# A change to a kernel

A Trainium2 kernel in raw Bass. Each change is traced through the code before it is run; then its result is given, and at the end why.

## The inputs

From the reference program:

~~~python
D_MODEL = 1024
BATCH = 1
SEQ = 1024
DEPTH = 2
CHUNK = 64
HEAD_DIM = 64
MIX_WIDTH = D_MODEL
SWA_Q_HEADS = MIX_WIDTH // (2 * HEAD_DIM)
SWA_KV_HEADS = SWA_Q_HEADS // 4
SWA_GROUP = SWA_Q_HEADS // SWA_KV_HEADS
SWA_WINDOW = 128
SWA_WINDOW_CHUNKS = SWA_WINDOW // CHUNK
FOX_HEADS = MIX_WIDTH // (2 * HEAD_DIM)
SWA_WIDTH = SWA_Q_HEADS * HEAD_DIM
SWA_KV_WIDTH = SWA_KV_HEADS * HEAD_DIM
FOX_WIDTH = FOX_HEADS * HEAD_DIM
ROPE_THETA = 10000.0
RMS_EPS = 1e-6
Q_BLOCK = 128
SPLIT_SIZES = (SWA_WIDTH, SWA_KV_WIDTH, SWA_KV_WIDTH, SWA_WIDTH,
               FOX_WIDTH, FOX_WIDTH, FOX_WIDTH, FOX_HEADS, FOX_WIDTH)
IN_WIDTH = SWA_WIDTH + 2 * SWA_KV_WIDTH + SWA_WIDTH + 3 * FOX_WIDTH + FOX_HEADS + FOX_WIDTH
kernel_name = "hybrid_swa_sink_fox_parallel_heads"
_drawn_inputs = setup_inputs
def setup_inputs(seed: int = 0) -> dict:
    key = jax.random.key(seed)
    ks = jax.random.split(key, 7)
    x = jax.random.normal(ks[0], (BATCH, SEQ, D_MODEL), jnp.float32)
    w_in = jax.random.normal(ks[1], (DEPTH, D_MODEL, IN_WIDTH), jnp.float32) * D_MODEL ** -0.5
    b_f = 3.0 + 0.5 * jax.random.normal(ks[2], (DEPTH, FOX_HEADS), jnp.float32)
    sinks = 0.5 * jax.random.normal(ks[3], (DEPTH, SWA_Q_HEADS), jnp.float32)
    w_out = jax.random.normal(ks[4], (DEPTH, MIX_WIDTH, D_MODEL), jnp.float32) * MIX_WIDTH ** -0.5
    g_pre = 1.0 + 0.02 * jax.random.normal(ks[5], (DEPTH, D_MODEL), jnp.float32)
    g_post = 1.0 + 0.02 * jax.random.normal(ks[6], (DEPTH, D_MODEL), jnp.float32)
    return {"x": x, "w_in": w_in, "b_f": b_f, "sinks": sinks, "w_out": w_out,
            "g_pre": g_pre, "g_post": g_post}
def setup_inputs(seed=0):
    import zlib
    import numpy as np
    out = dict(_drawn_inputs(seed))
    spreads = {}
    factors = {'sinks': 8.0}
    for name, (base, spread) in spreads.items():
        noise = np.random.default_rng([zlib.crc32(name.encode()), seed]).standard_normal(out[name].shape)
        drawn = base * np.exp(spread * noise) if base else spread * noise
        out[name] = __import__('jax').numpy.asarray(drawn.astype(out[name].dtype))
    for name, factor in factors.items():
        out[name] = (out[name] * factor).astype(out[name].dtype)
    return out
~~~

## The kernel

This version passes the check below. Parts that the changes do not touch are left out, as marked.

~~~python
from contextlib import ExitStack
import concourse.bass as bass
import numpy as np
from concourse import mybir
P = 128
D_MODEL = 1024
SEQ = 1024
DEPTH = 2
HEAD = 64
CHUNK = 64
SWA_HEADS = 8
FOX_HEADS = 8
SWA_KV = 2
EPS = 1e-6
SCALE = HEAD ** -0.5
KT = D_MODEL // P
NB = SEQ // P
HALF = 512
TILES = 8
SWA_TILES = 4
FRESH = 1 + TILES - SWA_TILES
SLOTS = 8
# ... lines 23 to 32 left out
CHUNKS = [("K", 0), ("Q", 0), ("V", 0)]
# ... lines 34 to 39 left out
AT = {key: n for n, key in enumerate(CHUNKS)}
# ... lines 41 to 58 left out
class Unit:
    def __init__(self, layer, tile, slot):
        self.layer, self.tile, self.slot = layer, tile, slot
        self.m, self.head = divmod(slot, 2)
        self.place = tile * SLOTS + slot
        self.index = layer * TILES * SLOTS + self.place
        self.fox = tile >= SWA_TILES
# ... lines 66 to 85 left out
    def set_slot(self, a):
        return 2 * (self.place % SETS) + a
class Plan:
    def __init__(self):
        self.fill, self.use, self.units, self.turned = {}, {}, {}, {}
        self.scores_by_tile, self.steps_by_tile = {}, {}
        self.scores = self.steps = 0
        for layer in range(DEPTH):
# ... lines 94 to 102 stand in the diff
            pending = []
            for t in range(TILES):
                if t >= SWA_TILES:
# ... lines 106 to 136 left out
    def turn(self, *keys):
        for key in keys:
            self.use[key] = self.uses_now()
    def fills(self, layer, *keys):
        for key in keys:
            self.fill[(layer,) + key] = len(self.fill)
    def finish(self, u):
        for step in u.steps:
            step.use = self.uses_now()
# ... lines 146 to 166 stand in the diff
        def bank(name, n=1):
            return ctx.enter_context(nc.psum_tensor(name, [P, n * HALF], F32))
        def sem(name):
            return ctx.enter_context(nc.semaphore(name))
        trunk = nc.dram_tensor("trunk", [DEPTH - 1, SEQ, D_MODEL], F32).ap()
# ... lines 172 to 174 left out
        mixed = sb("mixed", [P, KT, SEQ])
# ... lines 176 to 179 left out
        f_w = sb("f_w", [P, KT, FSPLIT + FOX_HEADS], F32R)
        q_both = sb("q_both", [P, 2, 2, SEQ], F32R)
        k_hi = sb("k_hi", [P, 2, SEQ], F32R)
# ... lines 183 to 190 stand in the diff
        posb = sb("posb", [P, 2, SEQ])
        rope = sb("rope", [P, 2, HALF])
        stage = sb("stage", [P, HALF])
        o_tmp = sb("o_tmp", [P, 2 * P])
        ident = sb("ident", [P, P])
        ident_bf = sb("ident_bf", [P, P], BF16)
        causal = sb("causal", [P, P], BF16)
# ... lines 198 to 215 stand in the diff
        pre_loaded = sem("pre_loaded")
        post_loaded = sem("post_loaded")
# ... lines 218 to 226 left out
        f_split = sem("f_split")
        squared = sem("squared")
# ... lines 229 to 235 stand in the diff
        proj_free = sem("proj_free")
        kq_hi = sem("kq_hi")
# ... lines 238 to 247 left out
        turn_done = sem("turn_done")
        turn_free = sem("turn_free")
        score_done = sem("score_done")
        score_free = sem("score_free")
        nmax_ready = sem("nmax_ready")
        exp_done = sem("exp_done")
        sink_done = sem("sink_done")
        den_ready = sem("den_ready")
        rden_ready = sem("rden_ready")
# ... lines 257 to 260 left out
        o_copied = sem("o_copied")
        o_summed = sem("o_summed")
# ... lines 263 to 269 stand in the diff
        SCAN_END = len(SCAN) % 2
        N_POSB = 16 * (1 + 2 * (TILES - SWA_TILES))
        def filled(layer, kind, t, h=0):
            return plan.fill[layer, kind, t, h] + 1
        def number(layer, chunk):
            return layer * NCH + AT[chunk]
        def used(g):
            layer, n = divmod(g, NCH)
            kind, t = CHUNKS[n]
# ... lines 279 to 285 stand in the diff
            sorted((k for k in plan.fill if k[1] in "KQ"), key=plan.fill.get))}
        rotations = [k for k in kq_rank if k[2] < SWA_TILES]
        last_turn = {u.index: u.steps[-1].use + 1 for u in plan.units.values()}
        def norm_at_layer(layer, i):
            return layer * NB + i + 1
# ... lines 291 to 296 stand in the diff
            return 16 * (2 * phase + i // 4 + 1)
        def head_of(t, head):
            return t + SWA_TILES * head
        def probs_before(u, which=""):
            fox = u.layer * (TILES - SWA_TILES) * SLOTS + max(u.place - SWA_TILES * SLOTS, 0)
# ... lines 302 to 308 left out
        def _(sp):
            def broadcast(dst, row, n, done):
                sp.dma_start(dst, row.broadcast_to([P, n])).then_inc(done, 16)
            def weights(layer, n):
                g = layer * NCH + n
                if g >= 2:
                    sp.wait_ge(w_split, g - 1)
                sp.dma_start(w_raw[:, g % 2], w_chunks[layer, n]).then_inc(w_loaded[g % 2], 16)
            def load_rows(layer, i):
                src = trunk[layer - 1] if layer else x
                sp.dma_start(x_row[i % 4], src[i * P:(i + 1) * P]).then_inc(x_loaded[i % 4], 16)
            def residual_rows(layer, i):
                if i >= 4:
                    sp.wait_ge(x_stored[i % 4], 16 * (2 * layer + 1))
                    if layer + 1 < DEPTH:
                        sp.wait_ge(xn_ready, norm_at_layer(layer + 1, i - 4))
                load_rows(layer, i)
            def store_rows(layer, i):
                sp.wait_ge(x_ready, layer * NB + i + 1)
# ... lines 328 to 335 stand in the diff
            weights(0, 0)
            sp.dma_start(posb[:], rotary).then_inc(posb_loaded, 16)
            sp.dma_start(stage[:, 0:P], causal_in).then_inc(consts_loaded, 16)
            sp.dma_start(window[:], window_in).then_inc(consts_loaded, 16)
            sp.dma_start(sink_c[:], sinks.rearrange("(o l) h -> o l h", o=1).broadcast_to(
                [P, DEPTH, SWA_HEADS])).then_inc(consts_loaded, 16)
            sp.dma_start(bf_c[:], b_f).then_inc(consts_loaded, 16)
            sp.dma_start(f_raw[:], w_gates[0]).then_inc(f_loaded, 16)
            weights(0, 1)
            for i in range(4, NB):
                sp.wait_ge(xn_ready, i - 3)
# ... lines 347 to 349 left out
            for layer in range(DEPTH):
                more = layer + 1 < DEPTH
                for n in range(4, NCH):
                    if n == AT["K", SWA_TILES]:
                        sp.wait_ge(c_summed, (layer + 1) * len(SCAN))
                        sp.dma_start(c_dram[layer], forget[SCAN_END]).then_inc(c_stored, 16)
                        if more:
                            sp.wait_ge(f_split, layer + 1)
                            sp.dma_start(f_raw[:], w_gates[layer + 1]).then_inc(f_loaded, 16)
                    for t in range(SWA_TILES, TILES):
                        if n == AT["K", t] + 3:
                            sp.wait_ge(c_stored, 16 * (layer + 1))
                            sp.wait_ge(score_free, plan.scores_by_tile[layer, t - 1])
# ... lines 363 to 395 stand in the diff
        def _(pool):
            pool.memset(half_c[:], -0.5).then_inc(consts_set, 1)
# ... lines 398 to 420 left out
            def forget_sums(layer, j0, j1):
                for j in range(j0, j1):
                    d = SCAN[j]
                    src, dst = forget[j % 2], forget[1 - j % 2]
                    if j == 0:
                        pool.wait_ge(c_step, (layer + 1) * N_C)
                    else:
                        pool.wait_ge(c_summed, layer * len(SCAN) + j)
# ... lines 429 to 445 stand in the diff
                for n in range(2, AT["O", 0]):
                    split(layer * NCH + n)
# ... lines 448 to 452 left out
                split(layer * NCH + AT["O", 1])
                for j in range(2 * KT):
# ... lines 455 to 469 stand in the diff
                if use >= 2:
                    pe.wait_ge(turn_free, use - 1)
                return turn[use % 2]
            def four_turns(use, src):
# ... lines 474 to 477 left out
                mm.then_inc(turn_done, 1)
# ... lines 479 to 497 left out
            def forget_logits(layer, h):
                pe.wait_ge(f_split, layer + 1)
                pe.wait_ge(turn_free, plan.use["norm", layer, 4 * h + 3, 1] + 1)
                b = take_proj_bank(plan.fill[layer, "F", 0, h])
                cols = slice(h * HALF, (h + 1) * HALF)
                for k in range(KT):
                    nc.tensor.matmul(b[0:FSPLIT + FOX_HEADS, :], f_w[:, k, :],
                                     act_hi[:, k, cols], start=(k == 0), stop=False,
                                     skip_group_check=True)
                for k in range(KT):
                    mm = nc.tensor.matmul(b[0:FOX_HEADS, :], f_w[:, k, 0:FOX_HEADS],
                                          act_lo[:, k, cols], start=False, stop=(k == KT - 1),
                                          skip_group_check=True)
                mm.then_inc(proj_done, 1)
            def project(layer, kind, t, h, k0=0, k1=KT):
# ... lines 513 to 537 left out
                    pe.wait_ge(proj_free, filled(u.layer, "Q", u.tile, 1))
                    if u.fox:
                        pe.wait_ge(proj_free, filled(u.layer, "K", u.tile, 1))
# ... lines 541 to 569 left out
            def multiply_values(u, i):
                o, step = mix[u.index % 2], u.steps[i]
                first, last = i == 0, i == len(u.steps) - 1
# ... lines 573 to 596 left out
            def slot_fill(layer, t, slot, i0, i1):
                for i in range(i0, i1):
                    if KSTEPS * slot + i < len(fill_steps(t)):
                        step = fill_steps(t)[KSTEPS * slot + i]
# ... lines 601 to 622 stand in the diff
                        for h in range(2):
                            start_unit(pending[0])
# ... lines 625 to 652 left out
                for j in range(2, 2 * KT):
# ... lines 654 to 656 left out
                    if layer + 1 < DEPTH and j in NORM_TURN_AT:
                        norm_turns(layer + 1, NORM_TURN_AT[j])
# ... lines 659 to 680 stand in the diff
                    act.wait_ge(turn_done, use + 1)
                    nc.scalar.activation(act_hi[:, 4 * g:4 * g + 4, i * P:(i + 1) * P],
                                         turn[use % 2][:].rearrange("p (k s) -> p k s", k=4),
                                         ACT.Copy).then_inc(h_hi, 1)
# ... lines 685 to 689 left out
            def swap_halves(layer, kind, t, h):
                n = rotations.index((layer, kind, t, h))
                act.wait_ge(proj_done, filled(layer, kind, t, h))
                if kind == "K" and h == 0 and layer:
                    act.wait_ge(turn_done, plan.use["O", layer - 1, 2 * KT - 1] + 1)
                if n:
                    act.wait_ge(rope_sum, n)
                b = proj[plan.fill[layer, kind, t, h] % 2]
                for q in range(4):
                    mv = nc.scalar.activation(rope[32 * q:32 * q + 32, 1],
                                              b[32 * (q ^ 1):32 * (q ^ 1) + 32, :], ACT.Copy)
                mv.then_inc(rope_swapped, 1)
            def round_half(layer, kind, t, h):
# ... lines 703 to 708 left out
                if t < SWA_TILES:
                    act.wait_ge(rope_sum, rotations.index((layer, kind, t, h)) + 1)
                    src = rope[:, 0]
                else:
                    act.wait_ge(proj_done, filled(layer, kind, t, h))
                    src = proj[plan.fill[layer, kind, t, h] % 2][:]
# ... lines 715 to 756 left out
            def normalise_first(u):
                if u.fox:
# ... lines 759 to 761 left out
                    nc.scalar.activation(row, row, ACT.Copy,
                                         scale=rden[:, s:s + 1]).then_inc(first_ready, 1)
# ... lines 764 to 783 left out
            def round_weights(g):
                s = g % 2
                act.wait_ge(w_loaded[s], 16 * (g // 2 + 1))
                act.wait_ge(proj_done, used(g - 2))
                nc.scalar.activation(w_hi[:, s], w_raw[:, s], ACT.Copy).then_inc(w_hi_act, 1)
            def fills_done(layer, t, slot):
                for kind, tt, h in finished_fills(t, slot):
# ... lines 791 to 794 left out
                    elif kind == "Q":
                        round_half(layer, kind, tt, h)
            def rotated_fills(layer, t, slot):
# ... lines 798 to 819 stand in the diff
                swap_halves(layer, "Q", 0, 1)
                round_half(layer, "Q", 0, 1)
                value_hi(layer, 0, 0)
                pending = []
                for t in range(TILES):
# ... lines 825 to 835 left out
                    for slot in range(SLOTS):
# ... lines 837 to 844 left out
                            probs_hi(old, 2, 3)
                        if pending:
# ... lines 847 to 856 stand in the diff
                                mixed_hi(layer, ts, h)
                        pending.append(plan.units[layer, t, slot])
# ... lines 859 to 866 stand in the diff
                for j in range(2, 2 * KT):
# ... lines 868 to 912 stand in the diff
                                                   gain_pre, ALU.mult, ALU.mult).then_inc(xn_ready, 1)
            def norm_lo(layer, i):
                rows = slice(i * P, (i + 1) * P)
                for g in range(2):
                    use = plan.use["norm", layer, i, g]
                    ks = slice(4 * g, 4 * g + 4)
                    dve.wait_ge(h_hi, 2 * (layer * NB + i) + g + 1)
                    nc.vector.tensor_tensor(act_lo[:, ks, rows],
                                            turn[use % 2][:].rearrange("p (k s) -> p k s", k=4),
                                            act_hi[:, ks, rows].bitcast(F32),
                                            ALU.subtract).then_inc(turn_free, 1)
            def forget_logits(layer, h):
                cols = slice(h * HALF, (h + 1) * HALF)
                z, minus = forget[0][:, cols], forget[1][:, cols]
                b = proj[plan.fill[layer, "F", 0, h] % 2]
                dve.wait_ge(proj_done, filled(layer, "F", 0, h))
                nc.vector.tensor_scalar(z, b[FSPLIT:FSPLIT + FOX_HEADS, :],
                                        bf_c[:, layer:layer + 1], None,
                                        ALU.add).then_inc(c_step, 1)
                dve.wait_ge(c_step, layer * N_C + h + 1)
                nc.vector.tensor_tensor(z, b[0:FOX_HEADS, :], z, ALU.add).then_inc(proj_free, 1)
                dve.wait_ge(proj_free, filled(layer, "F", 0, h))
                nc.vector.scalar_tensor_tensor(minus, z, -1.0, z, ALU.mult,
                                               ALU.min).then_inc(z_ready, 1)
# ... lines 937 to 940 left out
            def rotate(layer, kind, t, h):
# ... lines 942 to 958 left out
            def split_half(layer, kind, t, h):
                cols = slice(h * HALF, (h + 1) * HALF)
                if t < SWA_TILES:
                    src = rope[:, 0]
                else:
                    src = proj[plan.fill[layer, kind, t, h] % 2][:]
                dve.wait_ge(kq_hi, kq_rank[layer, kind, t, h] + 1)
                for head, own in enumerate(HEAD_ROWS):
                    if kind == "Q":
                        lo = nc.vector.scalar_tensor_tensor(
                            q_both[HEAD_ROWS[1 - head], t % 2, head, cols], src[own], SCALE,
                            q_both[own, t % 2, head, cols].bitcast(F32), ALU.mult, ALU.subtract)
                    else:
                        lo = nc.vector.tensor_tensor(k_lo[own, cols], src[own],
                                                     k_hi[own, head, cols].bitcast(F32), ALU.subtract)
                lo.then_inc(proj_free, 1)
# ... lines 975 to 991 left out
                nc.vector.tensor_copy(stage[:], proj[plan.fill[layer, "V", t, h] % 2][:]).then_inc(
                    proj_free, 1)
            def stage_outputs(layer, j):
                dve.wait_ge(proj_done, filled(layer, "O", j))
                if j >= 2:
                    dve.wait_ge(turn_done, plan.use["O", layer, j - 2] + 1)
                elif j == 0:
                    dve.wait_ge(proj_free, filled(layer, "Q", SWA_TILES - 1, 1))
                nc.vector.tensor_copy(rope[:, j % 2],
                                      proj[plan.fill[layer, "O", j, 0] % 2][:]).then_inc(proj_free, 1)
            def out_rows(layer, j):
                use = plan.use["O", layer, j]
                half, c = divmod(j, KT)
                dve.wait_ge(turn_done, use + 1)
                if j == 0:
# ... lines 1007 to 1015 stand in the diff
                        gate_half(layer, tt, h)
                    elif kind == "O":
# ... lines 1018 to 1029 left out
            def bias_scores(u, i0, i1):
# ... lines 1031 to 1037 left out
                if u.place >= SETS and i0 == 0:
                    dve.wait_ge(turn_done, last_turn[u.index - SETS])
                for a, j in u.chunk_order[i0:i1]:
                    s = u.set_slot(a)
                    index, c0, n = u.score_chunks[a][j]
                    dve.wait_ge(score_done, index + 1)
                    w0 = 2 * P - u.width(a)
                    bias = posb[:, u.head, c0:c0 + n] if u.fox else window[:, w0:w0 + n]
                    nc.vector.tensor_tensor_reduce(prob[:, s, c0:c0 + n], score[index % 2][:, 0:n],
# ... lines 1047 to 1059 stand in the diff
                    nc.vector.tensor_scalar(nmax[:, s:s + 1], peak[:, s, 0:1],
                                            *args).then_inc(nmax_ready, 1)
            def probs_lo(u, i0, i1):
                for step in u.steps[i0:i1]:
                    dve.wait_ge(pt_hi_done, step.index + 1)
                    s = step.index % 2
                    nc.vector.tensor_tensor(pt_lo[:, s, 0:step.width],
                                            turn[step.use % 2][:, 0:step.width],
# ... lines 1068 to 1082 stand in the diff
                    s = u.set_slot(a)
                    dve.wait_ge(rden_ready, 2 * u.index + a + 1)
                    row = prob[:, s, 0:u.width(a)]
                    nc.vector.tensor_scalar(row, row, rden[:, s:s + 1], None,
                                            ALU.mult).then_inc(prob_ready, 1)
            def sum_output(u):
                if u.tile == TILES - 2 and u.slot == 0:
                    dve.wait_ge(c_stored, 16 * (u.layer + 1))
                dve.wait_ge(o_copied, u.index + 1)
                nc.vector.tensor_tensor(mixed[u.rows, u.tile, 2 * P * u.m:2 * P * (u.m + 1)],
                                        mix[u.index % 2][u.rows, 0:2 * P],
                                        o_tmp[u.rows], ALU.add).then_inc(o_summed, 1)
# ... lines 1095 to 1103 left out
            def finish_late(layer, t, slot):
                if slot:
# ... lines 1106 to 1109 left out
                    if slot > 1:
                        for kind, tt, h in finished_fills(t, slot - 2):
                            if kind == "Q" and tt < SWA_TILES:
                                split_half(layer, kind, tt, h)
                elif t and not (t in range(SWA_TILES, TILES) and not outputs):
# ... lines 1115 to 1136 stand in the diff
                rotate(layer, "Q", 0, 1)
                split_half(layer, "Q", 0, 1)
                forget_logs(layer)
# ... lines 1140 to 1197 left out
                for j in range(3, 2 * KT):
                    stage_outputs(layer, j)
# ... lines 1200 to 1217 stand in the diff
    starts = np.cumsum([0, swa, kv, kv, swa, fox, fox, fox, FOX_HEADS])
    qa, ka, va, ga, qb, kb, vb, fb, gb = (int(s) for s in starts)
# ... lines 1220 to 1222 left out
    for kind, t in CHUNKS:
# ... lines 1224 to 1243 left out
def constants():
    half = HEAD // 2
# ... lines 1246 to 1268 left out
    args = [nc.dram_tensor(name, a.shape, mybir.dt.from_np(a.dtype), kind="ExternalInput").ap()
            for name, a in arrays.items()]
# ... lines 1271 to 1274 left out
~~~

## The check

Each version is built for the chip and then run in the instruction-level simulator with its race detector on. The run must end, and the outputs must be finite and agree with the reference within bounds. A version can fail by a data race, a semaphore race, a deadlock, NaN or inf, wrong values, a read of memory that it has not written, or a refusal by the build. The simulator fills memory that was never written with NaN and refuses most reads of bytes that still belong to an earlier tile.

## Change 1, to the kernel above

~~~diff
--- before.py
+++ after.py
@@ -94,9 +94,8 @@
             if not layer:
                 self.turn(*[("norm", 0, i, g) for i in range(4) for g in range(2)])
             self.fills(layer, ("K", 0, 0))
-            self.turn(*[("norm", layer, i, g) for i in (4, 5) for g in range(2)])
             self.fills(layer, ("Q", 0, 0))
-            self.turn(*[("norm", layer, i, g) for i in (6, 7) for g in range(2)])
+            self.turn(*[("norm", layer, i, g) for i in range(4, NB) for g in range(2)])
             self.fills(layer, ("F", 0, 0), ("K", 0, 1), ("F", 0, 1), ("Q", 0, 1), ("V", 0, 0),
                        ("V", 0, 1))
             self.turn(("V", layer, 0, 0), ("V", layer, 0, 1))
@@ -146,21 +145,13 @@
             step.index = self.steps
             self.steps += 1
         self.steps_by_tile[u.layer, u.tile] = self.steps
-NORM_TURN_AT = {10: 0, 11: 1, 14: 2, 15: 3}
-PIECE_AT = {8: ("scale", 0), 9: ("add", 0), 10: ("norm", 0),
-            12: ("scale", 2), 13: ("add", 2), 14: ("norm", 2)}
-def norm_order():
-    order = [("norm", 0, i) for i in range(NB)]
-    for layer in range(DEPTH):
-        for i in range(0, NB, 2):
-            order += [("out", layer, i), ("out", layer, i + 1)]
-            if layer + 1 < DEPTH:
-                order += [("norm", layer + 1, i), ("norm", layer + 1, i + 1)]
-    return order
+NORM_TURN_AT = {11: 0, 12: 1, 13: 2, 14: 3}
+ADD_AT = {8: 0, 9: 2}
+SQUARE_AT = {9: 0, 10: 2}
+NORM_AT = {10: 0, 11: 2}
 def hybrid_trunk(nc, x, w_chunks, w_gates, b_f, sinks, g_pre, g_post, rotary, ident_in, causal_in,
                  window_in, out):
     plan = Plan()
-    norm_at = {key: n for n, key in enumerate(norm_order())}
     with ExitStack() as ctx:
         def sb(name, shape, dt=F32):
             return ctx.enter_context(nc.sbuf_tensor(name, shape, dt))
@@ -183,8 +174,8 @@
         k_lo = sb("k_lo", [P, SEQ], F32R)
         v_sb = sb("v_sb", [P, NB, 4 * HEAD], F32R)
         prob = sb("prob", [P, 2 * SETS, SEQ])
-        x_row = [prob[:, i] for i in range(4)]
-        gain_pre, gain_post = prob[:, 4], prob[:, 5]
+        x_row = [prob[:, i] for i in (0, 1, 4, 5)]
+        gain_pre, gain_post = prob[:, 2], prob[:, 3]
         forget = [mixed[0:FOX_HEADS, TILES - 1], mixed[0:FOX_HEADS, TILES - 2]]
         pt_hi = sb("pt_hi", [P, 2, HALF], F32R)
         pt_lo = sb("pt_lo", [P, 2, HALF], F32R)
@@ -198,18 +189,22 @@
         window = sb("window", [P, 2 * P])
         sink_c = sb("sink_c", [P, DEPTH, SWA_HEADS])
         bf_c = sb("bf_c", [FOX_HEADS, DEPTH])
-        half_c = sb("half_c", [P, 1])
+        half_c = sb("half_c", [P, 4])
         peak = sb("peak", [P, 2 * SETS, 2])
         nmax = sb("nmax", [P, 2 * SETS])
         rsum = sb("rsum", [P, 2 * SETS])
         esink = sb("esink", [P, 2 * SETS])
         rden = sb("rden", [P, 2 * SETS])
-        stat = sb("stat", [P, len(norm_at), 3])
+        stat = sb("stat", [P, DEPTH * NB, 3])
+        out_sq = sb("out_sq", [P, NB, KT])
+        out_stat = sb("out_stat", [P, 2 * DEPTH, 3, 4])
         proj = [bank(f"proj{i}") for i in range(2)]
         score_banks = bank("score", 2)
         score = [score_banks[:, i * HALF:(i + 1) * HALF] for i in range(2)]
         turn = [bank(f"turn{i}") for i in range(2)]
-        mix = [bank(f"mix{i}") for i in range(2)]
+        mix_banks = bank("mix", 2)
+        mix = [mix_banks[:, i * HALF:(i + 1) * HALF] for i in range(2)]
+        ident_loaded = sem("ident_loaded")
         consts_loaded = sem("consts_loaded")
         consts_set = sem("consts_set")
         masks_set = sem("masks_set")
@@ -229,7 +224,10 @@
         ms_ready = sem("ms_ready")
         rstd_ready = sem("rstd_ready")
         xn_ready = sem("xn_ready")
-        y_scaled = sem("y_scaled")
+        out_squared = sem("out_squared")
+        out_summed = sem("out_summed")
+        out_ms_ready = sem("out_ms_ready")
+        out_rstd_ready = sem("out_rstd_ready")
         x_ready = sem("x_ready")
         h_hi = sem("h_hi")
         proj_done = sem("proj_done")
@@ -263,7 +261,7 @@
         gated = sem("gated")
         y_hi_done = sem("y_hi_done")
         y_ready = sem("y_ready")
-        N_CONST = 5
+        N_CONST = 4
         SCAN = [1 << j for j in range(10)]
         assert SCAN[-1] * 2 == SEQ
         N_C = 3
@@ -279,7 +277,7 @@
             return filled(layer, kind, t, 0 if kind == "O" else 1)
         def rounded_by_act(g):
             layer, n = divmod(g, NCH)
-            return n >= AT["O", 4] or (layer and n < 2)
+            return n >= AT["O", 2] or (layer and n < 3)
         def rounded_before(g):
             return sum(rounded_by_act(i) == rounded_by_act(g) for i in range(g))
         kq_rank = {key: n for n, key in enumerate(
@@ -291,6 +289,9 @@
         split_order = [key for slot in range(SLOTS) for key in split_slots(slot)] + [(TILES - 1, 1)]
         def split_rank(layer, t, h):
             return layer * 2 * TILES + split_order.index((t, h))
+        def gains_free(layer):
+            return max(last_turn[u.index] for u in plan.units.values()
+                       if u.layer == layer and u.set_slot(0) == 2)
         def values_of(layer, t):
             return layer * FRESH + (0 if t < SWA_TILES else t - SWA_TILES + 1)
         def x_count(phase, i):
@@ -328,8 +329,8 @@
                 dst = trunk[layer] if layer + 1 < DEPTH else out
                 sp.dma_start(dst[i * P:(i + 1) * P], x_row[i % 4]).then_inc(x_stored[i % 4], 16)
             load_rows(0, 0)
+            sp.dma_start(ident[:], ident_in).then_inc(ident_loaded, 16)
             load_rows(0, 1)
-            sp.dma_start(ident[:], ident_in).then_inc(consts_loaded, 16)
             broadcast(gain_pre, g_pre[0:1], D_MODEL, pre_loaded)
             load_rows(0, 2)
             load_rows(0, 3)
@@ -363,33 +364,30 @@
                             for h in range(2):
                                 j = 2 * (t - SWA_TILES) + h
                                 broadcast(posb[:, h], c_dram[layer, j:j + 1], SEQ, posb_loaded)
+                    if n == AT["O", 3]:
+                        sp.wait_ge(turn_done, gains_free(layer))
+                        broadcast(gain_post, g_post[layer:layer + 1], D_MODEL, post_loaded)
+                        if more:
+                            broadcast(gain_pre, g_pre[layer + 1:layer + 2], D_MODEL, pre_loaded)
                     if n == AT["O", 5]:
                         sp.wait_ge(turn_done, plan.turned[layer])
                         for i in range(4):
                             residual_rows(layer, i)
-                        broadcast(gain_post, g_post[layer:layer + 1], D_MODEL, post_loaded)
                         if more:
-                            broadcast(gain_pre, g_pre[layer + 1:layer + 2], D_MODEL, pre_loaded)
                             sp.dma_start(posb[:], rotary).then_inc(posb_loaded, 16)
+                    if n == AT["O", 13]:
+                        for i in range(4):
+                            store_rows(layer, i)
                     weights(layer, n)
+                for i in range(4, NB):
+                    residual_rows(layer, i)
                 if more:
-                    weights(layer + 1, 0)
-                for i in (0, 1):
+                    for n in range(3):
+                        weights(layer + 1, n)
+                for i in range(4, NB):
                     store_rows(layer, i)
                 if more:
-                    weights(layer + 1, 1)
-                for i in (4, 5):
-                    residual_rows(layer, i)
-                for i in (2, 3):
-                    store_rows(layer, i)
-                if more:
-                    weights(layer + 1, 2)
-                for i in (6, 7):
-                    residual_rows(layer, i)
-                if more:
                     weights(layer + 1, 3)
-                for i in range(4, NB):
-                    store_rows(layer, i)
             for i in range(4):
                 sp.wait_ge(x_stored[i], 16 * 2 * DEPTH)
         @block.gpsimd
@@ -429,17 +427,22 @@
                     pool.tensor_copy(dst[:, 0:d], src[:, 0:d])
                     pool.tensor_tensor(dst[:, d:SEQ], src[:, d:SEQ], src[:, 0:SEQ - d],
                                        ALU.add).then_inc(c_summed, 1)
-            def rstd(kind, layer, i):
-                for n in (norm_at[kind, layer, i], norm_at[kind, layer, i + 1]):
-                    pool.wait_ge(ms_ready, n + 1)
-                    pool.tensor_tensor(stat[:, n, 2:3], stat[:, n, 1:2], half_c[:],
-                                       ALU.pow).then_inc(rstd_ready, 1)
-            rstd("norm", 0, 0)
+            def rstd(layer, i):
+                n = layer * NB + i
+                pool.wait_ge(ms_ready, n // 2 + 1)
+                pool.tensor_tensor(stat[:, n:n + 2, 2], stat[:, n:n + 2, 1], half_c[:, 0:2],
+                                   ALU.pow).then_inc(rstd_ready, 1)
+            def out_rstd(layer, half):
+                n = 2 * layer + half
+                pool.wait_ge(out_ms_ready, n + 1)
+                pool.tensor_tensor(out_stat[:, n, 2], out_stat[:, n, 1], half_c[:],
+                                   ALU.pow).then_inc(out_rstd_ready, 1)
+            rstd(0, 0)
+            rstd(0, 2)
             split(0)
-            rstd("norm", 0, 2)
-            rstd("norm", 0, 4)
+            rstd(0, 4)
+            rstd(0, 6)
             split(1)
-            rstd("norm", 0, 6)
             gate_weights(0)
             for layer in range(DEPTH):
                 more = layer + 1 < DEPTH
@@ -455,15 +458,14 @@
                     g = layer * NCH + AT["O", j] + 2
                     if g < DEPTH * NCH:
                         split(g)
-                    kind, i = PIECE_AT.get(j, ("", 0))
-                    if kind == "scale":
-                        rstd("out", layer, i)
-                    if kind == "norm" and more:
-                        rstd("norm", layer + 1, i)
+                    if j == KT:
+                        out_rstd(layer, 0)
+                    if j in NORM_AT and more:
+                        rstd(layer + 1, NORM_AT[j])
+                out_rstd(layer, 1)
                 for i in (4, 6):
-                    rstd("out", layer, i)
                     if more:
-                        rstd("norm", layer + 1, i)
+                        rstd(layer + 1, i)
         @block.tensor
         def _(pe):
             def take_turn_bank(use):
@@ -601,22 +603,23 @@
                         if step:
                             kind, tt, h, k = step
                             project(layer, kind, tt, h, k, k + 1)
-            pe.wait_ge(masks_set, 2)
+            pe.wait_ge(ident_loaded, 16)
             for layer in range(DEPTH):
                 if not layer:
                     for i in range(4):
                         norm_turns(layer, i)
                 project(layer, "K", 0, 0)
+                project(layer, "Q", 0, 0)
                 norm_turns(layer, 4)
                 norm_turns(layer, 5)
-                project(layer, "Q", 0, 0)
+                forget_logits(layer, 0)
                 norm_turns(layer, 6)
                 norm_turns(layer, 7)
-                forget_logits(layer, 0)
                 project(layer, "K", 0, 1)
                 forget_logits(layer, 1)
                 project(layer, "Q", 0, 1)
                 new_values(layer, 0)
+                pe.wait_ge(masks_set, 2)
                 pending = []
                 for t in range(TILES):
                     if t >= SWA_TILES:
@@ -659,22 +662,30 @@
                 out_turns(layer, 2 * KT - 1)
         @block.scalar
         def _(act):
-            act.wait_ge(masks_set, 2)
-            def square(kind, layer, i):
+            def square(layer, i):
                 for r in (i, i + 1):
-                    n = norm_at[kind, layer, r]
-                    if kind == "norm" and layer:
+                    n = layer * NB + r
+                    if layer:
                         act.wait_ge(x_ready, (layer - 1) * NB + r + 1)
-                    elif kind == "norm":
+                    else:
                         act.wait_ge(x_loaded[r % 4], x_count(0, r))
-                    else:
-                        last = 2 * KT - 1 if r >= 4 else KT - 1
-                        act.wait_ge(turn_free, plan.use["O", layer, last] + 1)
                     if n:
                         act.wait_ge(squared, n)
-                    src = x_row[r % 4] if kind == "norm" else mixed[:, r]
-                    nc.scalar.activation(score_banks[:], src, ACT.Square,
+                    nc.scalar.activation(mix_banks[:], x_row[r % 4], ACT.Square,
                                          accum_out=stat[:, n, 0:1]).then_inc(squared, 1)
+            def square_outputs(layer, j):
+                use = plan.use["O", layer, j]
+                half, c = divmod(j, KT)
+                act.wait_ge(turn_done, use + 1)
+                if j % KT == 0:
+                    if layer or half:
+                        act.wait_ge(out_summed, 2 * layer + half)
+                for s in range(4):
+                    to = P * (4 * (j % 2) + s)
+                    sq = nc.scalar.activation(score_banks[:, to:to + P],
+                                              turn[use % 2][:, s * P:(s + 1) * P], ACT.Square,
+                                              accum_out=out_sq[:, 4 * half + s, c:c + 1])
+                sq.then_inc(out_squared, 1)
             def norm_hi(layer, i):
                 for g in range(2):
                     use = plan.use["norm", layer, i, g]
@@ -798,22 +809,28 @@
                 for kind, tt, h in finished_fills(t, slot):
                     if kind == "Q" and tt < SWA_TILES:
                         round_half(layer, kind, tt, h)
-            for i in (0, 2):
-                square("norm", 0, i)
-                norm_hi(0, i)
-                norm_hi(0, i + 1)
+            square(0, 0)
+            square(0, 2)
             for layer in range(DEPTH):
                 more = layer + 1 < DEPTH
-                for i in (4, 6):
-                    if layer == 0:
-                        square("norm", 0, i)
-                    else:
-                        square("out", layer - 1, i)
-                        square("norm", layer, i)
-                    norm_hi(layer, i)
-                    norm_hi(layer, i + 1)
-                    swap_halves(layer, "K" if i == 4 else "Q", 0, 0)
-                    round_half(layer, "K" if i == 4 else "Q", 0, 0)
+                if layer == 0:
+                    norm_hi(0, 0)
+                    norm_hi(0, 1)
+                    square(0, 4)
+                    norm_hi(0, 2)
+                    norm_hi(0, 3)
+                    swap_halves(0, "K", 0, 0)
+                else:
+                    swap_halves(layer, "K", 0, 0)
+                    square(layer, 4)
+                round_half(layer, "K", 0, 0)
+                square(layer, 6)
+                norm_hi(layer, 4)
+                norm_hi(layer, 5)
+                swap_halves(layer, "Q", 0, 0)
+                norm_hi(layer, 6)
+                norm_hi(layer, 7)
+                round_half(layer, "Q", 0, 0)
                 swap_halves(layer, "K", 0, 1)
                 round_half(layer, "K", 0, 1)
                 forget_exps(layer)
@@ -847,10 +864,10 @@
                             normalise_first(pending[-1])
                         if old:
                             probs_hi(old, 3, 4)
+                        if slot > 1:
+                            rotated_fills(layer, t, slot - 2)
                         if old:
                             copy_output(old)
-                        if slot:
-                            rotated_fills(layer, t, slot - 1)
                         fills_done(layer, t, slot)
                         if t == TILES - 1:
                             for ts, h in split_slots(slot):
@@ -859,8 +876,11 @@
                 probs_hi(pending[0], 0, 2)
                 exponentials(pending[1])
                 normalise_first(pending[1])
+                round_weights(number(layer, ("O", 2)))
                 probs_hi(pending[0], 2, 4)
                 copy_output(pending[0])
+                round_weights(number(layer, ("O", 3)))
+                square_outputs(layer, 0)
                 probs_hi(pending[1], 0, 4)
                 copy_output(pending[1])
                 mixed_hi(layer, TILES - 1, 1)
@@ -868,45 +888,46 @@
                     g = layer * NCH + AT["O", j] + 2
                     if g < DEPTH * NCH:
                         round_weights(g)
-                    kind, i = PIECE_AT.get(j, ("", 0))
-                    if kind == "scale":
-                        square("out", layer, i)
-                    if kind == "norm" and more:
-                        square("norm", layer + 1, i)
+                    square_outputs(layer, j - 1)
+                    if more and j in SQUARE_AT:
+                        square(layer + 1, SQUARE_AT[j])
                     if more and j in NORM_TURN_AT:
                         norm_hi(layer + 1, NORM_TURN_AT[j])
-            for i in (4, 6):
-                square("out", DEPTH - 1, i)
+                square_outputs(layer, 2 * KT - 1)
         @block.vector
         def _(dve):
-            dve.wait_ge(consts_loaded, 16 * N_CONST)
-            nc.vector.tensor_copy(ident_bf[:], ident[:]).then_inc(masks_set, 1)
-            nc.vector.tensor_copy(causal[:], stage[:, 0:P]).then_inc(masks_set, 1)
-            def mean_squares(kind, layer, i):
-                for n in (norm_at[kind, layer, i], norm_at[kind, layer, i + 1]):
-                    dve.wait_ge(squared, n + 1)
-                    nc.vector.tensor_scalar(stat[:, n, 1:2], stat[:, n, 0:1], 1.0 / D_MODEL, EPS,
-                                            ALU.mult, ALU.add).then_inc(ms_ready, 1)
-            def scale_rows(layer, i):
-                mean_squares("out", layer, i)
-                dve.wait_ge(post_loaded, 16 * (layer + 1))
-                for r in (i, i + 1):
-                    n = norm_at["out", layer, r]
-                    dve.wait_ge(rstd_ready, n + 1)
-                    nc.vector.scalar_tensor_tensor(mixed[:, r], mixed[:, r], stat[:, n, 2:3],
-                                                   gain_post, ALU.mult, ALU.mult).then_inc(y_scaled, 1)
+            def set_masks():
+                dve.wait_ge(ident_loaded, 16)
+                dve.wait_ge(consts_loaded, 16 * N_CONST)
+                nc.vector.tensor_copy(ident_bf[:], ident[:]).then_inc(masks_set, 1)
+                nc.vector.tensor_copy(causal[:], stage[:, 0:P]).then_inc(masks_set, 1)
+            def mean_squares(layer, i):
+                n = layer * NB + i
+                dve.wait_ge(squared, n + 2)
+                nc.vector.tensor_scalar(stat[:, n:n + 2, 1], stat[:, n:n + 2, 0], 1.0 / D_MODEL, EPS,
+                                        ALU.mult, ALU.add).then_inc(ms_ready, 1)
+            def out_mean_squares(layer, half):
+                n = 2 * layer + half
+                dve.wait_ge(out_squared, (n + 1) * KT)
+                nc.vector.tensor_reduce(out_stat[:, n, 0], out_sq[:, 4 * half:4 * half + 4],
+                                        mybir.AxisListType.X, ALU.add).then_inc(out_summed, 1)
+                dve.wait_ge(out_summed, n + 1)
+                nc.vector.tensor_scalar(out_stat[:, n, 1], out_stat[:, n, 0], 1.0 / D_MODEL, EPS,
+                                        ALU.mult, ALU.add).then_inc(out_ms_ready, 1)
             def add_rows(layer, i):
+                n = 2 * layer + i // 4
+                dve.wait_ge(out_rstd_ready, n + 1)
+                dve.wait_ge(turn_free, plan.use["O", layer, KT * (i // 4 + 1) - 1] + 1)
                 for r in (i, i + 1):
                     dve.wait_ge(x_loaded[r % 4], x_count(1 + layer, r))
-                    dve.wait_ge(y_scaled, layer * NB + r + 1)
-                    nc.vector.tensor_tensor(x_row[r % 4], x_row[r % 4], mixed[:, r],
-                                            ALU.add).then_inc(x_ready, 1)
+                    nc.vector.scalar_tensor_tensor(x_row[r % 4], mixed[:, r],
+                                                   out_stat[:, n, 2, r % 4:r % 4 + 1], x_row[r % 4],
+                                                   ALU.mult, ALU.add).then_inc(x_ready, 1)
             def norm_rows(layer, i):
-                mean_squares("norm", layer, i)
                 dve.wait_ge(pre_loaded, 16 * (layer + 1))
+                dve.wait_ge(rstd_ready, (layer * NB + i) // 2 + 1)
                 for r in (i, i + 1):
-                    n = norm_at["norm", layer, r]
-                    dve.wait_ge(rstd_ready, n + 1)
+                    n = layer * NB + r
                     if layer:
                         dve.wait_ge(x_ready, (layer - 1) * NB + r + 1)
                     nc.vector.scalar_tensor_tensor(mixed[:, r], x_row[r % 4], stat[:, n, 2:3],
@@ -1007,9 +1028,13 @@
                     dve.wait_ge(y_ready, split_rank(layer, 6, 1) + 1)
                 if j == KT:
                     dve.wait_ge(y_ready, split_rank(layer, 7, 1) + 1)
-                nc.vector.tensor_copy(mixed[:, 4 * half:4 * half + 4, c * P:(c + 1) * P],
-                                      turn[use % 2][:].rearrange("p (s d) -> p s d", s=4)
-                                      ).then_inc(turn_free, 1)
+                dve.wait_ge(out_squared, 2 * KT * layer + j + 1)
+                dve.wait_ge(post_loaded, 16 * (layer + 1))
+                gains = gain_post[:, c * P:(c + 1) * P].rearrange("p (o d) -> p o d", o=1)
+                nc.vector.tensor_tensor(mixed[:, 4 * half:4 * half + 4, c * P:(c + 1) * P],
+                                        turn[use % 2][:].rearrange("p (s d) -> p s d", s=4),
+                                        gains.broadcast_to([P, 4, P]), ALU.mult
+                                        ).then_inc(turn_free, 1)
             def fills_done(layer, t, slot):
                 for kind, tt, h in finished_fills(t, slot):
                     if kind == "G":
@@ -1047,13 +1072,17 @@
                                                    bias, 1.0, -3e38, ALU.subtract, ALU.max,
                                                    peak[:, s, j:j + 1]).then_inc(score_free, 1)
             def row_maxima(u):
+                if not u.fox:
+                    s, h = u.set_slot(0), head_of(u.tile, u.head)
+                    dve.wait_ge(score_free, u.score_chunks[1][-1][0] + 1)
+                    nc.vector.tensor_scalar(nmax[:, s:s + 2], peak[:, s:s + 2, 0],
+                                            sink_c[:, u.layer, h:h + 1], -1.0, ALU.max,
+                                            ALU.mult).then_inc(nmax_ready, 2)
+                    return
                 for a in range(2):
                     s = u.set_slot(a)
                     dve.wait_ge(score_free, u.score_chunks[a][-1][0] + 1)
-                    if not u.fox:
-                        h = head_of(u.tile, u.head)
-                        args = (sink_c[:, u.layer, h:h + 1], -1.0, ALU.max, ALU.mult)
-                    elif len(u.score_chunks[a]) > 1:
+                    if len(u.score_chunks[a]) > 1:
                         args = (peak[:, s, 1:2], -1.0, ALU.max, ALU.mult)
                     else:
                         args = (-1.0, None, ALU.mult)
@@ -1068,15 +1097,18 @@
                                             pt_hi[:, s, 0:step.width].bitcast(F32),
                                             ALU.subtract).then_inc(turn_free, 1)
             def denominators(u):
+                if not u.fox:
+                    s, count = u.set_slot(0), (u.layer * SWA_TILES + u.tile) * SLOTS + u.slot + 1
+                    dve.wait_ge(exp_done, 2 * u.index + 2)
+                    dve.wait_ge(sink_done, 2 * count)
+                    nc.vector.tensor_tensor(rsum[:, s:s + 2], rsum[:, s:s + 2], esink[:, s:s + 2],
+                                            ALU.add).then_inc(den_ready, 1)
+                    dve.wait_ge(den_ready, count)
+                    nc.vector.reciprocal(rden[:, s:s + 2], rsum[:, s:s + 2]).then_inc(rden_ready, 2)
+                    return
                 for a in range(2):
-                    n, s = 2 * u.index + a, u.set_slot(a)
-                    dve.wait_ge(exp_done, n + 1)
-                    if not u.fox:
-                        count = 2 * ((u.layer * SWA_TILES + u.tile) * SLOTS + u.slot) + a + 1
-                        dve.wait_ge(sink_done, count)
-                        nc.vector.tensor_tensor(rsum[:, s:s + 1], rsum[:, s:s + 1],
-                                                esink[:, s:s + 1], ALU.add).then_inc(den_ready, 1)
-                        dve.wait_ge(den_ready, count)
+                    s = u.set_slot(a)
+                    dve.wait_ge(exp_done, 2 * u.index + a + 1)
                     nc.vector.reciprocal(rden[:, s:s + 1], rsum[:, s:s + 1]).then_inc(rden_ready, 1)
             def normalise(u):
                 for a in range(u.fox, 2):
@@ -1115,22 +1147,40 @@
                     fills_done(layer, t - 1, SLOTS - 1)
                 if outputs:
                     sum_output(outputs.pop(0))
-            for i in (0, 2):
-                norm_rows(0, i)
-                norm_lo(0, i)
-                norm_lo(0, i + 1)
             for layer in range(DEPTH):
                 more = layer + 1 < DEPTH
-                for i in (4, 6):
-                    if layer:
-                        scale_rows(layer - 1, i)
-                        add_rows(layer - 1, i)
-                    norm_rows(layer, i)
-                    norm_lo(layer, i)
-                    norm_lo(layer, i + 1)
-                    rotate(layer, "K" if i == 4 else "Q", 0, 0)
-                    split_half(layer, "K" if i == 4 else "Q", 0, 0)
+                if layer == 0:
+                    for i in (0, 2):
+                        mean_squares(0, i)
+                        norm_rows(0, i)
+                    norm_lo(0, 0)
+                    norm_lo(0, 1)
+                    mean_squares(0, 4)
+                    norm_rows(0, 4)
+                    norm_lo(0, 2)
+                    norm_lo(0, 3)
+                    rotate(0, "K", 0, 0)
+                    split_half(0, "K", 0, 0)
+                    mean_squares(0, 6)
+                    norm_rows(0, 6)
+                else:
+                    add_rows(layer - 1, 4)
+                    rotate(layer, "K", 0, 0)
+                    mean_squares(layer, 4)
+                    add_rows(layer - 1, 6)
+                    split_half(layer, "K", 0, 0)
+                    norm_rows(layer, 4)
+                    mean_squares(layer, 6)
+                    norm_rows(layer, 6)
+                norm_lo(layer, 4)
+                norm_lo(layer, 5)
+                rotate(layer, "Q", 0, 0)
+                norm_lo(layer, 6)
+                norm_lo(layer, 7)
+                split_half(layer, "Q", 0, 0)
                 forget_logits(layer, 0)
+                if layer == 0:
+                    set_masks()
                 rotate(layer, "K", 0, 1)
                 split_half(layer, "K", 0, 1)
                 forget_logits(layer, 1)
@@ -1200,18 +1250,16 @@
                     if more and j - 1 in NORM_TURN_AT:
                         norm_lo(layer + 1, NORM_TURN_AT[j - 1])
                     out_rows(layer, j - 1)
-                    kind, i = PIECE_AT.get(j, ("", 0))
-                    if kind == "scale":
-                        scale_rows(layer, i)
-                    if kind == "add":
-                        add_rows(layer, i)
-                    if kind == "norm" and more:
-                        norm_rows(layer + 1, i)
-                if more:
-                    norm_lo(layer + 1, 3)
+                    if j == KT:
+                        out_mean_squares(layer, 0)
+                    if j in ADD_AT:
+                        add_rows(layer, ADD_AT[j])
+                    if j in NORM_AT and more:
+                        mean_squares(layer + 1, NORM_AT[j])
+                        norm_rows(layer + 1, NORM_AT[j])
                 out_rows(layer, 2 * KT - 1)
+                out_mean_squares(layer, 1)
             for i in (4, 6):
-                scale_rows(DEPTH - 1, i)
                 add_rows(DEPTH - 1, i)
 def w_in_columns():
     swa, kv, fox = SWA_HEADS * HEAD, SWA_KV * HEAD, FOX_HEADS * HEAD
~~~

### Trace

1. Hunks in order.
- Plan: the norm turns of rows 4 and 5 move after the Q fill.
- Tables: `NORM_TURN_AT`, `ADD_AT`, `SQUARE_AT`, `NORM_AT` replace `PIECE_AT`/`norm_order`.
- Buffers: `x_row` = prob 0,1,4,5; gains = prob 2,3; `half_c` [P,4]; new `out_sq`, `out_stat`; `mix` becomes one two-bank tensor.
- Semaphores: `ident_loaded` and `out_*` added, `y_scaled` removed, `N_CONST` 5→4. `rounded_by_act` changes to O,2 and `n < 3`; `gains_free` is new.
- SP: loads and stores reordered. Pool: paired `rstd`, `out_rstd`.
- PE: starts on `ident_loaded`, with `masks_set` awaited later.
- ACT: `square` writes mix; `square_outputs` writes score; `round_weights` called for O,2 and O,3.
- DVE: `set_masks` moved, `add_rows` fused, gain applied in `out_rows`, paired maxima and denominators.

2. Turn and projection start, layer 0. Fills are K, Q, F0, K1, F1, Q1, on alternating proj banks. PE issues K, Q, norms 4 and 5, F0, norms 6 and 7, matching the plan if F0 takes no turn. DVE does `norm_lo` 0,1, rows 4, `norm_lo` 2,3, rotate K, split K, then rows 6. ACT does `norm_hi` 0,1, square 4, `norm_hi` 2,3, swap K, round K, square 6. Pool's `rstd(0, 4)` follows `split(0)`, which needs only its load. Is there a cycle at rows 4? `norm_rows(0, 4)` needs square 4, which needs `norm_hi` 1, whose turns need `norm_lo` 0. DVE has already issued that. No cycle.

3. Statistics. `mean_squares` waits `squared >= n + 2`, n = 0, 2, ..., 14, and increments `ms_ready` once per pair; Pool waits `n // 2 + 1`, and `norm_rows` the same count on `rstd_ready`. Last pair: n=14, count 8. The pairs are consistent. `row_maxima` and `denominators` raise the old per-half semaphores by 2 and `den_ready` by 1 with a matching count.

4. `square_outputs`. Output j writes score columns at 512*(j%2). Is the write of j+2 ordered after that of j? `out_rows(j)` waits `out_squared >= 16*layer + j + 1` and frees the turn; PE needs that free for a later turn; ACT waits `turn_done` of j+2. Closed by `dve.wait_ge(out_squared, 2 * KT * layer + j + 1)`. `out_sq` is reused under `out_summed >= 2*layer + half`. The reader's wait is (n+1)*8: 8, 16, 24, 32. Consistent.

5. Mix as scratch. Layer 0 squares precede any unit. In layer 1, `square(1, 0)` waits `x_ready`, raised by DVE after its last `sum_output`, which read mix. Ordered.

6. Gains. `gains_free` takes the last turn of units with `set_slot(0) == 2`, so prob 2 and 3 have been read before the broadcasts at O,3. Rows at 0,1,4,5 load at O,5 after `plan.turned`. The layer-1 unit waits on `x_stored` lie in left-out lines, so they cannot decide this.

7. Output tail. At j=8 DVE sums half 0 after `out_rows(7)`; Pool does `out_rstd` after `split(O,10)`; `add_rows(0, 0)` follows. ACT's `round_weights(O,10)` waits for the projection of O,8, which needs no later DVE step than stage 6. Rows 2 follow at j=9, norms at j=10 and 11, and SP stores 0..3 before weights O,13. No cycle there. `add_rows` has mixed, a per-partition scalar and `x_row`, all SBUF from partition 0, so its operands are legal. `out_rows` reads one PSUM tensor and one SBUF broadcast, also legal.

8. Constants. The removed block at DVE's head was `dve.wait_ge(consts_loaded, 16 * N_CONST)`. Its cover was ident, causal, window, `sink_c` and `bf_c`. The four remaining DMAs give 64, so the count is right. Where is the wait now? In `set_masks`, called after:
`forget_logits(layer, 0)` / `if layer == 0:` / `set_masks()`.
What does `forget_logits(0, 0)` read? `bf_c[:, layer:layer + 1]`, as a pointer scalar. `bf_c` is written by `sp.dma_start(bf_c[:], b_f).then_inc(consts_loaded, 16)`. DVE meets the read before its wait.

9. Could another chain order that read? Its printed wait is `proj_done` for F0. PE's F0 waits `f_split` and turns; `f_split` concerns `f_raw`, under its own semaphore `f_loaded`, issued after `bf_c` on SP. PE's head now waits only `ident_loaded`; its `masks_set` wait comes after `new_values`. ACT's head wait on `masks_set` is gone. Gain, rows and rotary each have their own semaphores. A remaining link is that `f_raw` was issued behind `bf_c` on one queue. The Trainium skill's DMA page states that completion is not FIFO per issuing engine: a later DMA's full count says nothing about an earlier DMA's write. The kernel itself keeps `w_loaded` per slot, in line with that. The `bf_c` write and the DVE read are therefore unordered on the printed lines; bodies of the Pool helpers are left out, but none has a printed need for `consts_loaded`. In time the load probably lands early, so the value would be right; the fault is the missing order.

10. Other users of the moved wait. `stage[:, 0:P]` is copied by `set_masks` before the value copies overwrite stage. `window` and `sink_c` are first used by units, after it. `ident` is read by PE after `ident_loaded`. These close.

11. Rounding of weights. `rounded_by_act` now holds for O,2..O,15 and, in layer 1, n = 0, 1, 2. ACT calls in layer 0: O,2, O,3, then j = 2..15 with g = O,j + 2, that is O,4..O,15 and layer 1's 0 and 1: 16 calls. Pool resumes with `for n in range(2, AT["O", 0])`, which confirms that the j loop ends at n=1. Who rounds layer 1's n=2? `rounded_before` gives 14 + 2 = 16, so its round would be number 17. ACT's printed 17th call is layer 1's `round_weights(number(layer, ("O", 2)))`, after all units, and the units need V from n=2. The body of `split` is left out; if it awaits `w_hi_act` by that count, Pool stalls in layer 1 and the kernel hangs there.

12. Weighing. Two faults stand. The `bf_c` read is met in layer 0, near the start, and is unordered on every schedule that the printed semaphores allow. The missing rounding of chunk 2 is met only in layer 1 and would be a hang. The first one met is the unordered DMA write and DVE read of `bf_c`, so the forecast is a data race, with deadlock as the runner-up if the queue's issue order is taken as completion order.

Verdict before the run: it fails with a data race (chance of passing: 4 in 100).

### Result

The version deadlocked.

~~~text
DeadlockException: Deadlock detected!
simulate(): machine quiescent with 6 timeline(s) still parked — deadlock:
  Core 0: PE waits for PL, PL waits for ACT, ACT waits for PE.
  Core 0: PE is stuck at I-5147 (EventSemaphore, just before kernel.py:529): w_split (Sem120) is 44 and must be >= 45. PL I-617 (TensorTensor, kernel.py:417) would add 1, but PL is stuck at it; 39 more instructions would add to it.
  Core 0: PL is stuck at I-617 (TensorTensor, kernel.py:417): w_hi_act (Sem119) is 16 and must be >= 17. ACT I-11664 (Activation, kernel.py:799) would add 1, but comes 761 instructions after I-10506, where ACT is stuck; 13 more instructions would add to it.
  Core 0: ACT is stuck at I-10506 (EventSemaphore, just before kernel.py:754): turn_done (Sem146) is 170 and must be >= 171. PE I-5192 (Matmult, kernel.py:478) would add 1, but comes 42 instructions after I-5147, where PE is stuck; 137 more instructions would add to it.
  Core 0: DVE is stuck at I-13896 (EventSemaphore, just before kernel.py:1013): proj_done (Sem133) is 76 and must be >= 77. PE I-5171 (Matmult, kernel.py:533) would add 1, but comes 24 instructions after I-5147, where PE is stuck; 63 more instructions would add to it.
  Core 0: SP is stuck at I-220 (DMACopy, kernel.py:317): w_split (Sem120) is 44 and must be >= 45. PL I-617 (TensorTensor, kernel.py:417) would add 1, but PL is stuck at it; 39 more instructions would add to it.
~~~

## Trying a fix

Step 11 found this fault: PL holds `w_hi_act` at 16 and needs 17, so `w_split` stays 44 and PE parks. Layer 1's V chunk needs its round on ACT, once K,0,1 is projected. The unordered `bf_c` read of steps 8 and 9 is mended too, by calling `set_masks()` first.

~~~diff
--- before.py
+++ after.py
@@ -834,4 +834,6 @@
                 swap_halves(layer, "K", 0, 1)
                 round_half(layer, "K", 0, 1)
+                if layer:
+                    round_weights(number(layer, ("V", 0)))
                 forget_exps(layer)
                 swap_halves(layer, "Q", 0, 1)
@@ -1179,7 +1181,7 @@
                 norm_lo(layer, 7)
                 split_half(layer, "Q", 0, 0)
-                forget_logits(layer, 0)
                 if layer == 0:
                     set_masks()
+                forget_logits(layer, 0)
                 rotate(layer, "K", 0, 1)
                 split_half(layer, "K", 0, 1)
~~~

The new call is ACT's 17th round. SP issues that chunk's load without needing its split, and its `proj_done` wait is for K,0,1, which `swap_halves` has already awaited, so no cycle forms; O,2 becomes the 18th. `set_masks()` waits only for DMAs that SP issues unconditionally. The main risk is the rest of layer 1, which the deadlock hid, above all left-out waits on rows moved to prob 4 and 5. A pass is likely. Chance of passing: 84 in 100.

The patched version passed the check.

The run confirms the 17th round on ACT: the fault is cured and the check passes, though the patched version was not run on a chip. The `set_masks()` move is not proven needed, as no run tested it alone. It likely adds more order than needed: `forget_logits(layer, 0)` now also comes after the wait for the mask inputs' loads. A `bf_c` semaphore of its own would wait for less. The call could also stand before `round_half(layer, "K", 0, 1)`.

## Why change 1 failed

The deciding rule comes from the code's own counts: each chunk that `rounded_by_act` names needs one `round_weights` call on ACT, in chunk order and before any ACT instruction that needs that chunk's split. Before the change, `AT["O", 4]` and `n < 2` named just what the loop over j rounds. Widening the predicate at both ends needed calls at both ends. A chip would hang on the same semaphore values (not run).

The trace in hindsight. Step 11 reached the cause, but step 12 ranked it below a race on `bf_c` from steps 8 and 9. The failing run went past that read in layer 0 and reported no race before it stopped in layer 1. The patched version moves the wait ahead of the read, so its pass does not test the old order.

Step 9 misapplied the Trainium skill's DMA page. Its warning concerns a later DMA on few engines saying nothing about an earlier one on many. It also states that an engine's semaphore write lands after every earlier write of that engine, and that HWDGE takes the lowest-numbered engines. `bf_c` has 8 rows, so its load uses at most 8 engines. `sp.dma_start(f_raw[:], w_gates[0])` follows on the same queue and, if it spans 128 partitions, uses all 16. Its full count, reached through `f_split` and `proj_done`, then likely orders the read.

So "unordered on every schedule" in step 12, and "unordered" in the try, were concluded without checking which engines the two DMAs use. The hang rested on printed counts and calls; the wait inside `split` was left out, and the message confirms it.

To carry over. When a predicate that assigns work to an engine is widened, list that engine's calls in order against the predicate for every layer; one missing call leaves its semaphore short. Before saying that a later DMA's full count on one HWDGE queue does not cover an earlier DMA's writes, check whether the later one uses every engine that the earlier one uses.
